# A change to a kernel

A Trainium2 kernel in raw Bass. Each change is traced through the code before it is run; then its result is given, and at the end why.

## The inputs

From the reference program:

~~~python
D_MODEL = 1024
BATCH = 1
SEQ = 512
DEPTH = 2
HEAD_DIM = 64
A_HEADS = 8
A_KV_HEADS = 2
A_GROUP = A_HEADS // A_KV_HEADS
A_WINDOW = 128
A_BLOCK = 128
A_BAND_BLOCKS = 3
B_HEADS = 8
GRID_W = 64
B_MAX_ROWS = 8
B_WIN_C = 16
B_QBLOCK_C = 16
B_KBAND_C = 32
FFN_HIDDEN = -(-8 * D_MODEL // (3 * 256)) * 256
ROPE_THETA = 10000.0
EPS = 1e-6
NEG = -1e30
A_Q_W = A_HEADS * HEAD_DIM
A_KV_W = A_KV_HEADS * HEAD_DIM
B_W = B_HEADS * HEAD_DIM
IN_WIDTHS = [A_Q_W, A_KV_W, A_KV_W, B_W, B_W, B_W, D_MODEL, D_MODEL]
IN_COLS = sum(IN_WIDTHS)
IN_SPLITS = np.cumsum(IN_WIDTHS)[:-1].tolist()
RET_HEADS = 4
RET_HEAD_DIM = 128
RET_WIDTH = RET_HEADS * RET_HEAD_DIM
RET_CHUNK = 128
ROPE_BASE = 10000.0
HGRN_HEADS = 4
HGRN_HEAD_DIM = 128
HGRN_WIDTH = HGRN_HEADS * HGRN_HEAD_DIM
HGRN_CHUNK = 32
CONV_WIDTH = 512
CONV_KERNEL = 31
N_BRANCH = 3
D_FF = 2816
FFN_CONV_KERNEL = 3
ALPHA = (2.0 * DEPTH) ** 0.25
BETA = (8.0 * DEPTH) ** -0.25
LN_EPS = 1e-5
D_IN = sum(IN_SEGMENTS)
def setup_inputs(seed=0):
    out = dict(first_inputs(seed))
    for name, value in second_inputs(seed + 1).items():
        if name != "x":
            out[name + "_2"] = value
    return out
def setup_inputs(seed=0):
    import zlib
    import numpy as np
    out = dict(_drawn_inputs(seed))
    spreads = {}
    factors = {'attn_norm_g': 2.806,
     'q_norm_a': 8.0,
     'k_norm_a': 8.0,
     'sink_a': 8.0,
     'q_norm_b': 6.513,
     'k_norm_b': 6.383,
     'conv_ln_g_2': 2.845,
     'conv_ln_b_2': 2.936}
    for name, (base, spread) in spreads.items():
        noise = np.random.default_rng([zlib.crc32(name.encode()), seed]).standard_normal(out[name].shape)
        drawn = base * np.exp(spread * noise) if base else spread * noise
        out[name] = __import__('jax').numpy.asarray(drawn.astype(out[name].dtype))
    for name, factor in factors.items():
        out[name] = (out[name] * factor).astype(out[name].dtype)
    return out
~~~

## The kernel

This version passes the check below. Parts that the changes do not touch are left out, as marked.

~~~python
import collections
import itertools
import numpy as np
import concourse.bass as bass
from concourse import mybir
P = 128
SEQ = 512
TT = SEQ // P
D = 1024
DC = D // P
DEPTH = 2
PANEL = 2048
RAW_SLOTS = 3
HI_SLOTS = 2
LINE = 256
EPS1 = 1e-6
EPS2 = 1e-5
NEG = -1e30
ALPHA = (2.0 * DEPTH) ** 0.25
FFN_CHUNKS = 22
FFN_PARTS = ((0, 8), (8, 8), (16, 6))
FFN_PANELS = FFN_CHUNKS + 4 * len(FFN_PARTS)
A_HEADS = 8
REL_ROW, REL_ROWS, REL_PAD = 31, 15, 16
CONV_K = 31
LEVELS = (1, 2, 4, 8, 16, 32, 64)
# ... lines 27 to 29 left out
ALU = mybir.AluOpType
ACT = mybir.ActivationFunctionType
# ... lines 32 to 34 left out
def offsets(widths):
    out, at = {}, 0
    for k, w in widths.items():
        out[k] = at
        at += w
    return out, at
# ... lines 41 to 43 left out
LEAD_PANELS, LEAD_SPLIT = 2, 5
X_PARTS = 4
Z_FIRST = ((0, 1), (4, 5), (2, 3))
class Steps:
    def __init__(self, sems, known):
        self.sems, self.known = sems, known
        self.count, self.found = {e: 0 for e in sems}, {}
    def mark(self, eng, *names):
        self.count[eng] += 1
        for name in names:
            assert name not in self.found, name
            self.found[name] = (eng, self.count[eng])
        return self.sems[eng], 1
    def after(self, *name):
        if self.known is None:
            return self.sems["pe"], 1
        eng, count = self.known[name]
        return self.sems[eng], count
class Ring:
    def __init__(self, n, first=0):
        self.n, self.first, self.i, self.owner, self.slot, self.prev = n, first, 0, {}, {}, {}
    def take(self, name):
        s = self.first + self.i % self.n
        self.i += 1
        assert name not in self.slot, name
        self.slot[name], self.prev[name] = s, self.owner.get(s)
        self.owner[s] = name
class Schedule:
    def __init__(self):
        self.items, self.loads, self.splits = [], [], 0
        self.wide, self.small, self.long = Ring(3, 0), Ring(4, 3), Ring(1, 7)
        self.tmp = {}
        self.last_use = {}
        self.planned = []
        self.panels = 0
    def add(self, *item):
        self.items.append(item)
    def load_ahead(self, n):
        while self.panels < min(n + RAW_SLOTS, len(self.planned)):
            src, words = self.planned[self.panels]
            self.loads.append(("w", src, words, self.panels))
            self.panels += 1
    def split_ahead(self, n):
        while self.splits < min(n + 1, len(self.planned)):
            self.round_next()
            self.rest_next()
    def round_next(self):
        self.add("round", self.splits, self.planned[self.splits][1])
    def rest_next(self):
        self.add("rest", self.splits, self.planned[self.splits][1])
        self.splits += 1
    def begin(self, n):
        self.load_ahead(n)
        self.split_ahead(n)
    def bias(self, l, h):
        self.loads.append(("bias", (l, h), 0, None))
    def ada_rows(self, l, j):
        if j == 0:
            self.loads.append(("cond", l, 0, None))
        self.loads.append(("ada", (l, j), 0, None))
# ... lines 104 to 125 left out
                def piece(i=i, cc=cc, job=job, k0=k0):
                    if i == 0 and k0 == 0:
                        self.begin(n)
                    if k0 == 0:
                        self.wide.take(job)
                    self.add("mm", n, width, [(k, cc, job) for k in range(k0, min(nk, k0 + size))], nk, rhs)
                    if i == 0 and k0 == 0:
                        self.split_ahead(n + 1)
                    if then and k0 + size >= nk:
                        then(job)
                yield piece
    def temp(self, ring, n, name):
        self.tmp.setdefault(ring, Ring(n)).take(name)
    def bank(self, job):
        return next(r.slot[job] for r in (self.wide, self.small, self.long) if job in r.slot)
    def before(self, name):
        return next(r.prev[name] for r in (self.wide, self.small, self.long, *self.tmp.values()) if name in r.slot)
def plan_panels(s, per_layer, narrow):
    for l in range(DEPTH):
        for i in range(per_layer):
            s.planned.append((l * per_layer + i, narrow.get(i, PANEL)))
PANELS1, PANELS2, ADA_PANELS = 63, 82, 24
NARROW_WORDS = FFN_PARTS[-1][1] * 256
PROJ_WORDS = 4 * 256
def rms_sum(s, l, w, c):
    if c > 0:
        s.temp("sq", 2, ("sq", l, w, c))
    s.add("ssq", l, w, c)
def rms_chunk(s, l, w, c):
    s.add("h", l, w, c)
    rms_sum(s, l, w, c)
def rms_root(s, l, w):
    s.small.take(("ss", l, w))
    s.add("rstd", l, w)
# ... lines 160 to 182 left out
        def evacuate(c):
            if c == 5 or c >= 14:
                s.temp("vf", 2, ("vf", l, c))
            else:
                s.temp("sq", 2, ("sq", l, c))
                s.temp("qn", 4, ("qn", l, c))
            s.add("evz", l, c)
        def head_sum(c):
            if c == 5 or c >= 14:
                s.small.take(("vt", l, c))
                s.add("vt", l, c)
                return
            s.small.take(("ss", l, c))
            s.temp("rs", 2, ("rs", l, c))
            s.add("ss", l, c)
            if c < 5:
                s.small.take(("rot", l, c))
                s.temp("t1", 2, ("t1", l, c))
                s.add("rot", l, c)
        def head_scale(c):
            if c < 5:
                s.temp("t2", 1, ("t2", l, c))
                s.add("rope", l, c)
            elif 5 < c < 14:
                s.add("scale", l, c)
        def finish(*cs):
            for c in cs:
                head_sum(c)
            for c in cs:
                head_scale(c)
# ... lines 213 to 226 left out
        def gap(pieces=1):
            for _ in range(pieces):
                if todo:
                    todo.pop(0)()
        def paced(slots):
            total, done = len(todo), 0
            for i in range(1, slots + 1):
                while done < -(-total * i // slots):
                    gap()
                    done += 1
                yield
            while True:
                yield
# ... lines 240 to 254 left out
            def then(job):
                evacuate(job[2])
                lag.append(job[2])
                if len(lag) > 1:
                    head_sum(lag[-2])
                if len(lag) > 2:
                    head_scale(lag[-3])
# ... lines 262 to 266 left out
        def bias_pair(g):
            for h in (2 * g, 2 * g + 1):
                s.temp("bm", 2, ("bm", l, h))
                s.add("bias", l, h)
            if g < 7:
                load_bias_pair(g + 1)
        def load_bias_pair(g):
            for h in (2 * g, 2 * g + 1):
                s.temp("bias", 2, ("bias", l, h))
                s.bias(l, h)
# ... lines 277 to 322 left out
    def gated(job):
        s.temp("sg", 2, ("sg", l, br, job[3]))
        s.add("evgate", l, br, job[3])
    def mixed(job):
        c = job[3]
        if br == 0:
            s.temp("ym", 8, ("ym", l, c))
        else:
            s.temp("mt", 2, ("mt", l, br, c))
        s.add("evmix", l, br, c)
# ... lines 333 to 341 left out
def mixer_panels():
    def head(q, k, v, g, i):
        return [("z", (q, i), (k, i)), ("z", (v, i), (g, i))]
    def conv(c):
        return [("z", ("ca", c), ("cb", c))]
    def mixed(br, cg, qs=(0, 1)):
        return [(kind, br, 4 * cg + 2 * q) for q in qs for kind in ("gate", "yp")]
    ret = [head("rq", "rk", "rv", "rg", i) for i in range(4)]
    hgrn = [head("gq", "gf", "gi", "gg", i) for i in range(4)]
    heads = conv(0) + ret[0] + ret[1] + conv(1) + ret[2] + ret[3]
    heads += hgrn[0] + conv(2) + hgrn[1] + hgrn[2] + conv(3) + hgrn[3]
    return heads, mixed(0, 0) + mixed(0, 1) + mixed(1, 0) + mixed(1, 1), mixed(2, 0) + mixed(2, 1)
# ... lines 354 to 366 left out
MIX_FROM = (0, 4, 8)
TAPS_FIRST = (0, 0, 0)
def out_stages(s, n, l, column, between=lambda: None, halfway=None):
    for p in range(4):
        def evict(c):
            s.add("evout", l, c)
            column(c)
        def middle():
            if p == 2:
                halfway()
            evict(2 * p)
# ... lines 378 to 412 left out
            def evict(c):
                s.add("evdown", l, part, c)
                if last and column:
                    column(c)
            def middle():
                if p == 2:
                    halfway()
                evict(2 * p)
# ... lines 421 to 473 left out
        def step():
            group = chain.pop(0) if chain else ()
            for item in group:
                run(item)
            return group
        def gap(free):
            for _ in range(taps_beside(step(), free)):
                if conv:
                    run(conv.pop(0))
        def finish(branch, h):
            while any(item[2:4] == (branch, h) and item[0] not in ("orec", "oend") for group in chain for item in group):
                step()
        def follow(*groups):
            if chain and chain[-1][0][0] == "orec":
                orec, oend = chain.pop()
                groups = groups[:1] + (groups[1] + (orec,), groups[2], groups[3] + (oend,)) + groups[4:]
            chain.extend(groups)
# ... lines 491 to 506 left out
                def item(kind, *more):
                    return (kind, l, b, i, *more)
# ... lines 509 to 518 left out
        def gated(job):
            s.temp("sg", 2, ("sg",) + job[1:])
            s.add("evgate", *job[1:])
        def mixed(job):
            _, _, br, c = job
            if br == 0:
                s.temp("ym", 8, ("ym", l, c))
            else:
                s.temp("mt", 2, ("mt", l, br, c))
            s.add("evmix", l, br, c)
# ... lines 529 to 559 left out
                    then(job)
            else:
                for j, piece in enumerate(s.lazy_product(n, nk, 256, cols, rhs, then)):
                    piece()
                    if l == 0 and i == 1 and j == 0:
                        s.add("setup")
                    if l == 0 and i == 2 and j == 0:
                        s.add("sines")
                    if i <= len(heads + gates):
                        gap(TAPS_FIRST[i] if l == 0 and i < len(TAPS_FIRST) else 3 if kind == "z" else 2)
            n += 1
        out_end, ffn_end = n + 4, n + 4 + FFN_PANELS
        n = out_stages(s, n, l, lambda c: ln_column(s, out_end, l, "mix", c), halfway=lambda: ln_half(s, l, "mix"))
        layer_norm_stages(s, l, "mix", (l, "ffn"))
        if l + 1 < DEPTH:
            s.add("tables", l + 1)
        n = ffn_stages(s, n, l, lambda c: ln_column(s, ffn_end, l, "ffn", c), halfway=lambda: ln_half(s, l, "ffn"))
        layer_norm_stages(s, l, "ffn", (l + 1, "mix") if l + 1 < DEPTH else None)
    return s
def closing_hooks(s, l, w, nk, p, middle):
    if p == 0:
        return {}
    if p < 3:
        return {nk: middle}
    def gathered():
        s.small.take(("mn", l, w))
        s.small.take(("ss", l, w))
        middle()
    def close_six():
        s.add("lngather", l, w)
        s.add("lnsix", l, w)
    return {nk: gathered, nk + nk // 2 + 1: close_six}
def ln_half(s, l, w):
    s.small.take(("mh", l, w))
    s.add("lnhalf", l, w)
SQUARED = (0, 1, 4, 2, 3, 5)
def ln_column(s, n, l, w, c):
    for i in {4: (0, 1), 5: (2, 3)}.get(c, ()):
        s.add("lnc", l, w, i)
    for i in {4: (0, 1, 4), 5: (2, 3, 5), 6: (6,), 7: (7,)}.get(c, ()):
        if i > 0:
            s.temp("lsq", 5, ("lsq", l, w, i))
        s.add("lnsq", l, w, i)
    if c == 5:
        s.add("lnshift", l, w, 6)
        s.add("lnshift", l, w, 7)
    if c == 6:
        s.split_ahead(n)
def layer_norm_stages(s, l, w, after):
    s.temp("rs", 2, ("rs", l, w))
    s.add("lnend", l, w)
    if after:
        s.round_next()
    for k in range(DC):
        if after:
            s.temp("hf", 2, ("hf", *after, k))
# ... lines 616 to 618 left out
    if after:
        s.add("lnlo", *after, DC - 1)
        s.rest_next()
def psum_banks(nc):
    return [nc.psum_tensor(f"bank{b}", [P, 512], F32) for b in range(8)]
class Map:
    def __init__(self, nc, tag, at, end):
        self.nc, self.tag, self.at, self.end = nc, tag, at, end
    def put(self, name, shape, dtype=F32, size=4):
        words = int(np.prod(shape[1:]))
        t = self.nc.alloc_sbuf_tensor_at(f"{name}_{self.tag}", shape, dtype, offset=self.at)
        self.at += (words * size + 31) // 32 * 32
        assert self.at <= self.end, (name, self.at, self.end)
        return t
    def line(self):
        self.at = -(-self.at // LINE) * LINE
    def region(self, nbytes):
        r = Map(self.nc, self.tag, self.at, self.at + nbytes)
        self.at += nbytes
        assert self.at <= self.end, (self.at, self.end)
        return r
    def again(self, start, end):
        return Map(self.nc, self.tag, start, end)
def perm_out(ap):
    return ap.rearrange("p (c r) -> p r c", r=8)
def token_tiles(t):
    if t == 0:
        return (1, 0), 384
    if t == TT - 1:
        return (3, 2), 0
    return (t - 1, t, t + 1), 128
STEPS = tuple((g, t) for g in range(8) for t in range(TT))
HALF = len(STEPS) // 2
def pair(i):
    g, t = STEPS[i]
    return (2 * g, 2 * g + 1), t
class Common:
    def __init__(self, nc, tag, s, steps, keep, mem, landed):
        self.nc, self.tag, self.s, self.steps, self.keep, self.landed = nc, tag, s, steps, keep, landed
        at = mem.at
        self.raw = [mem.put(f"raw{i}", [P, PANEL]) for i in range(RAW_SLOTS)]
        over = mem.again(at, mem.at)
        self.wlo = [over.put(f"wlo{i}", [P, PANEL], R32) for i in range(RAW_SLOTS)]
        self.whi = [mem.put(f"whi{i}", [P, PANEL], R32) for i in range(HI_SLOTS)]
        self.Hhi = mem.put("Hhi", [P, DC, SEQ], R32)
        self.Hlo = mem.put("Hlo", [P, DC, SEQ], R32)
    def reuse(self, eng, name):
        prev = self.s.before(name)
        if prev is not None:
            eng.wait_ge(*self.steps.after("free", prev))
# ... lines 669 to 685 left out
    def split_hi(self, act, n, words):
        act.wait_ge(self.landed[n % RAW_SLOTS], 16 * (n // RAW_SLOTS + 1))
        if n >= HI_SLOTS:
            act.wait_ge(*self.steps.after(*self.s.last_use[n - HI_SLOTS]))
        self.nc.scalar.activation(self.whi[n % HI_SLOTS][:, 0:words], self.raw[n % RAW_SLOTS][:, 0:words],
                                  ACT.Copy).then_inc(*self.steps.mark("act", ("whi", n)))
    def split_lo(self, dve, n, words):
        dve.wait_ge(*self.steps.after("whi", n))
        self.nc.vector.tensor_tensor(self.wlo[n % RAW_SLOTS][:, 0:words], self.raw[n % RAW_SLOTS][:, 0:words],
                                     self.whi[n % HI_SLOTS][:, 0:words].bitcast(F32),
                                     ALU.subtract).then_inc(*self.steps.mark("dve", ("wlo", n)))
    def products(self, pe, seen, n, width, pieces, nk, rhs):
        whi = self.whi[n % HI_SLOTS][:, 0:PANEL].rearrange("p (k n) -> p k n", n=width)
# ... lines 699 to 736 left out
    def out_of(self, job):
        return self.bank[self.s.bank(job)]
    def slot(self, ring, name):
        return self.s.tmp[ring].slot[name]
    def root(self, act, dve, job, rs, scale, eps):
        nc, steps = self.nc, self.steps
        tile = self.rs[self.slot("rs", rs)][:]
        if act is not None:
            self.reuse(act, rs)
            act.wait_ge(*steps.after(*job))
            nc.scalar.activation(tile, self.out_of(job)[:], ACT.Sqrt, bias=self.keep.eps[eps][:, 0:1],
                                 scale=scale).then_inc(*steps.mark("act", ("root",) + rs, ("free", job)))
        if dve is not None:
            dve.wait_ge(*steps.after("root", *rs))
            nc.vector.reciprocal(tile, tile).then_inc(*steps.mark("dve", ("recip",) + rs))
        return tile
def gate_stage(k, act, l, br, c):
    s, steps = k.s, k.steps
    job, sg = ("gate", l, br, c), ("sg", l, br, c)
    act.wait_ge(*steps.after(*job))
    k.reuse(act, sg)
    k.nc.scalar.activation(k.sg[k.slot("sg", sg)][:], k.out_of(job)[:], ACT.Sigmoid)\
        .then_inc(*steps.mark("act", sg, ("free", job)))
# ... lines 760 to 780 left out
def split_stage(k, eng, which, src, hi, lo, ready, name, frees):
    nc, steps = k.nc, k.steps
    if which == "act":
        eng.wait_ge(*steps.after(*ready))
        nc.scalar.activation(hi, src, ACT.Copy).then_inc(*steps.mark("act", ("hi",) + name))
    if which == "pool":
        eng.wait_ge(*steps.after("hi", *name))
        nc.gpsimd.tensor_tensor(lo, src, hi.bitcast(F32), ALU.subtract)\
            .then_inc(*steps.mark("pool", name, ("free", frees)))
def build_tables(nc, dve, act, steps, name, pos_i, inv, tmp, cos, sin, known_pos, parts=(0, 1)):
    TWO_PI = 2.0 * np.pi
# ... lines 792 to 794 left out
    MAGIC = 12582912.0
    ang, n, *rs = tmp
    if dve is not None:
# ... lines 798 to 803 left out
        for f in parts:
# ... lines 805 to 811 left out
            dve.wait_ge(*steps.after(name, f, 1))
            nc.vector.tensor_scalar(n, n, MAGIC, None, ALU.subtract).then_inc(*steps.mark("dve", (name, f, 2)))
            dve.wait_ge(*steps.after(name, f, 2))
            nc.vector.scalar_tensor_tensor(out=r, in0=n, scalar=-C1, in1=ang, op0=ALU.mult, op1=ALU.add)\
# ... lines 816 to 834 left out
    def __init__(self, nc, mem):
        mem.line()
        self.X = mem.put("X", [P, DC, SEQ])
        self.ident = mem.put("ident", [P, P])
        self.ones = mem.put("ones", [P, P])
        self.mod = mem.put("mod", [P, DEPTH, 48])
        self.eps = {EPS1: mem.put("eps1", [P, 1]), EPS2: mem.put("eps2", [P, 1])}
        mem.line()
def block_one(nc, io, known, banks, two):
    from contextlib import ExitStack
    s = schedule_one()
    with ExitStack() as ctx:
        def sem(name):
            return ctx.enter_context(nc.semaphore(name + "_1"))
# ... lines 849 to 859 left out
        k.bank = banks
# ... lines 861 to 871 left out
        QA, KD, VA = mem.put("QA", [P, 4, SEQ]), mem.put("KD", [P, 2, SEQ]), mem.put("VA", [P, TT, P])
# ... lines 873 to 876 left out
        QB, KB, VB = mem.put("QB", [P, 4, SEQ]), mem.put("KB", [P, 4, SEQ]), mem.put("VB", [P, TT, 4 * P])
# ... lines 878 to 884 left out
        k.rs = [qa, mem.put("rs", [P, SEQ])]
        def shared(name, start, count):
            m = mem.again(start, start + count * SEQ * 4)
            return [m.put(f"{name}{i}", [P, SEQ]) for i in range(count)]
# ... lines 889 to 903 left out
        after, mark, slot, reuse = steps.after, steps.mark, k.slot, k.reuse
        X = keep.X
# ... lines 906 to 910 left out
        def vcol(l, name, c=0):
            j = V1[name] + c
            return vec[:, l, j:j + 1]
        def ktile(t):
            return slice(t * P, (t + 1) * P)
        def invert(dve, l, c):
            r = k.rs[slot("rs", ("rs", l, c))][:]
            dve.wait_ge(*after("root", l, c))
            nc.vector.reciprocal(r, r).then_inc(*mark("dve", ("recip", l, c)))
            dve.wait_ge(*after("recip", l, c))
        def scores_of(l, h, t):
            return sc[slot("sc", ("sc", l, h, t))][:, 0:len(token_tiles(t)[0]) * P]
        block = ctx.enter_context(nc.Block())
        @block.sync
        def _(sp):
            def load_bias(l, h):
                reuse(sp, ("bias", l, h))
                base = REL_PAD + (l * 8 + h - A_HEADS) * REL_ROWS * REL_ROW + 7 * REL_ROW - 16
                for r in range(8):
                    src = bass.AP(tensor=d["rel"].tensor, offset=base - REL_ROW * r,
                                  ap=[[1, 16], [REL_ROW, 8], [1, 48]])
                    sp.dma_start(rel[h % 2][r:P:8], src).then_inc(bias_landed[h % 2], 16)
            sp.dma_start(vec[:], d["vec1"]).then_inc(gain_landed, 16)
            def load_x(i):
                cs = slice(i * DC // X_PARTS, (i + 1) * DC // X_PARTS)
                sp.dma_start(X[:, cs], d["x"][:, cs]).then_inc(x_landed[i], 16)
                if i == X_PARTS - 1:
                    for dst, src in ((keep.ones[:], d["ones"]), (keep.eps[EPS1][:], d["eps1"])):
                        sp.dma_start(dst, src).then_inc(const_landed, 16)
            def load_masks():
                sp.dma_start(maskA[:], d["maskA"]).then_inc(mask_landed, 16)
                sp.dma_start(maskB[:], d["maskB"]).then_inc(mask_landed, 16)
            def load_cond(l):
                sp.wait_ge(*after("m", l, DC - 1))
                sp.dma_start(cond[:], d["c"].partition_broadcast(P)).then_inc(cond_landed, 16)
            def load_ada(l, j):
                if j >= 2:
                    sp.wait_ge(*after("mod", l, 2 * (j - 2) + 1))
                if j == 1:
                    sp.wait_ge(*after("cond", l))
                sp.dma_start(ada[j % 2][:], d["wada"][l * ADA_PANELS + j]).then_inc(ada_landed[j % 2], 16)
# ... lines 952 to 997 left out
        def _(act):
# ... lines 999 to 1006 left out
            for kind, *a in s.items:
# ... lines 1008 to 1025 left out
                elif kind == "rstd":
# ... lines 1027 to 1032 left out
                    nc.scalar.activation(RX[:], k.out_of(("ss", l, w))[:], ACT.Sqrt, bias=keep.eps[EPS1][:, 0:1],
                                         scale=1.0 / D).then_inc(*mark("act", ("norm", l, w), ("free", ("ss", l, w))))
                elif kind == "h":
                    l, w, c = a
                    if l > 0 or w == "ffn":
                        act.wait_ge(*after("x", l, w, c))
                    elif c % (DC // X_PARTS) == 0:
                        act.wait_ge(x_landed[c * X_PARTS // DC], 16)
                    nc.scalar.activation(k.Hhi[:, c], X[:, c], ACT.Identity,
                                         scale=vcol(l, "attn_g" if w == "attn" else "ffn_g", c))\
# ... lines 1043 to 1089 left out
                elif kind == "evy":
# ... lines 1091 to 1094 left out
                    if c >= 4:
                        dst = k.Uhi[:, c].rearrange("p (r c) -> p c r", r=8)
                        src = y.rearrange("p (c r) -> p c r", r=8)
                    nc.scalar.activation(dst, src, ACT.Copy).then_inc(*mark("act", ("yhi", l, c)))
                elif kind == "evgate":
                    l, br, c = a
# ... lines 1101 to 1122 left out
        def _(dve):
            for kind, *a in s.items:
# ... lines 1125 to 1136 left out
                elif kind == "rstd":
# ... lines 1138 to 1142 left out
                    dve.wait_ge(*after("norm", l, w))
                    nc.vector.reciprocal(RX[:], RX[:]).then_inc(*mark("dve", ("rnorm", l, w)))
                elif kind == "h":
                    l, w, c = a
# ... lines 1147 to 1269 left out
                elif kind == "soft2":
# ... lines 1271 to 1274 left out
                    if i < HALF:
                        nc.vector.tensor_tensor(den[:, i % 2], den[:, i % 2], es[:, i % 2], ALU.add)\
                            .then_inc(*mark("dve", ("den", l, i)))
                        dve.wait_ge(*after("den", l, i))
                    nc.vector.reciprocal(rec[:, i % 2], den[:, i % 2]).then_inc(*mark("dve", ("rec", l, i)))
                elif kind == "evy":
                    l, c = a
# ... lines 1282 to 1345 left out
        def _(pe):
            seen = set()
            for kind, *a in s.items:
# ... lines 1349 to 1352 left out
                elif kind == "rstd":
# ... lines 1354 to 1356 left out
                    reuse(pe, ("ss", l, w))
                    pe.wait_ge(*after("sqsum", l, w, DC - 1))
                    nc.tensor.matmul(k.out_of(("ss", l, w))[:], keep.ones[:], qa[:], start=True, stop=True)\
                        .then_inc(*mark("pe", ("ss", l, w)))
# ... lines 1361 to 1436 left out
def block_two(nc, io, known, banks, ctx):
    s = schedule_two()
    def sem(name):
        return ctx.enter_context(nc.semaphore(name + "_2"))
# ... lines 1441 to 1446 left out
    k.bank = banks
# ... lines 1448 to 1470 left out
    ON = mem.put("ON", [P, SEQ])
    AT = mem.put("AT", [P, 1280])
    RQ, RK = ([mem.put(f"{n}{i}", [P, SEQ]) for i in range(2)] for n in ("RQ", "RK"))
    k.sq = [mem.put(f"sq{i}", [P, SEQ]) for i in range(2)]
    k.rs = [mem.put(f"rs{i}", [P, SEQ]) for i in range(2)]
# ... lines 1476 to 1481 left out
    TL = mem.again(um.at - SEQ * 4, um.at).put("TL", [P, SEQ])
    hf = [mem.again(ulow + i * SEQ * 4, ulow + (i + 1) * SEQ * 4).put(f"hf{i}", [P, SEQ]) for i in range(2)]
    PAD = CONV_K - 1
# ... lines 1485 to 1501 left out
    after, mark, slot, reuse = steps.after, steps.mark, k.slot, k.reuse
    cq = vf[0]
    X, nv, act_e, ng, nt = keep.X, nc.vector, nc.scalar, nc.gpsimd, nc.tensor
    ring = dict(RQ=RQ, RK=RK, VV=VV, GG=GG, FT=FT, st=st, vf=vf, qf=qf, qr=qr, hf=hf, sq=k.sq, rs=k.rs, fs=fs,
                lsq=k.sq + more_sq, fa=fa, silu=silu, fw=fw, fv=fv)
    NCONST2 = 4
    def buf(name):
        return ring[name[0]][slot(name[0], name)][:]
    def vcol(l, name, c=0):
        j = V2[name] + c
        return vec[:, l, j:j + 1]
    def modcol(l, j):
        return keep.mod[:, l, j:j + 1]
    NORMS = {(0, "mix"): (0, "ln1", 0, 24), (0, "ffn"): (1, "ln2", 1, 0), (1, "mix"): (2, "ln1", 1, 24)}
    def normed(l, w, part, c):
        return coef[:, NORMS[l, w][0], part, c:c + 1]
    def tile(t, n=1):
        return slice(t * P, (t + n) * P)
    def halves(ap, L):
        return ap.rearrange("p (b two l) -> p b two l", two=2, l=L)
    tl_at, at = {}, 0
    for L in LEVELS[1:] + (128,):
        tl_at[L] = at
        at += SEQ // L
    def totals(l, h, L):
        return buf(("FT", l, "h", h)) if L == 1 else TL[:, tl_at[L]:tl_at[L] + SEQ // L]
    def at_col(j):
        return (0, 512, 896, 1152)[j]
    def residual(l, w, c):
        if l == 0 and w == "mix":
            nv.tensor_scalar(X[:, c], X[:, c], ALPHA, None, ALU.mult).then_inc(*mark("dve", ("scaled", l, w, c)))
        else:
            by = (l, "mix") if w == "ffn" else (l - 1, "ffn")
            nv.tensor_scalar(X[:, c], X[:, c], normed(*by, 2, c), normed(*by, 3, c), ALU.mult, ALU.add)\
                .then_inc(*mark("dve", ("scaled", l, w, c)))
    def shift_column(dve, ready, l, w, c):
        dve.wait_ge(*after(*ready))
        dve.wait_ge(*after("mh", l, w))
        names = [("free", ("mh", l, w))] if c == DC - 1 else []
        nv.scalar_tensor_tensor(out=X[:, c], in0=k.out_of(("mh", l, w))[:], scalar=-2.0 / D, in1=X[:, c],
                                op0=ALU.mult, op1=ALU.add).then_inc(*mark("dve", ("xs", l, w, c), *names))
    def sp_lead(sp, n):
        kind, src, words, panel = s.lead_loads[n]
        sp.dma_start(k.raw[panel % RAW_SLOTS][:, 0:words], d["w2"][src, :, 0:words]).then_inc(landed[panel % RAW_SLOTS], 16)
    def sp_work(sp):
        loads = [(vec[:], d["vec2"]), (invt[:], d["inv128"]), (pos_i[:], d["pos2"].partition_broadcast(P)),
                 (center[:], d["center"])]
        assert len(loads) == NCONST2
        for dst, src in loads:
            sp.dma_start(dst, src).then_inc(const_landed, 16)
        k.load_panels(sp, d["w2"])
        for c in range(DC):
            sp.wait_ge(*after("xn", DEPTH - 1, "ffn", c))
            sp.dma_start(d["out"][:, c], X[:, c]).then_inc(out_landed, 16)
        sp.wait_ge(out_landed, 16 * DC)
    def pool_work(pool):
        for kind, *a in s.items:
            if kind == "tables":
                l = a[0]
                if l > 0:
                    pool.wait_ge(*after("xc", l - 1, "mix", DC - 1))
                pool.dma_start(decay[:], d["decay"]).then_inc(table_landed, 16)
                pool.dma_start(level[:], d["level"]).then_inc(table_landed, 16)
            elif kind == "pad":
                l = a[0]
                if l > 0:
                    pool.wait_ge(*after("xr", l - 1, "ffn", DC - 1))
                ng.memset(Up[:, :, 0:PAD], 0.0).then_inc(*mark("pool", ("pad", l)))
            elif kind in ("evout", "evdown") and 1 <= a[-1] <= 3 and (kind == "evout" or a[1] == len(FFN_PARTS) - 1):
# ... lines 1571 to 1588 left out
            elif kind == "lnend":
                l, w = a
                pool.wait_ge(*after("ms", l, w))
                for c in range(1, DC - 1):
                    ng.tensor_tensor(X[:, c], X[:, c], msb[:], ALU.subtract).then_inc(*mark("pool", ("xm", l, w, c)))
            elif kind == "rrot":
                l, b, h, t = a
# ... lines 1596 to 1638 left out
    def act_work(act, items):
        for kind, *a in items:
# ... lines 1641 to 1646 left out
            elif kind == "sines":
                act.wait_ge(const_landed, 16 * NCONST2)
                act.wait_ge(*after("lbdiff"))
                act_e.activation(lb[:, 1], lb[:, 1], ACT.Sigmoid).then_inc(*mark("act", ("lb1",)))
                act_e.activation(oml[:, 1], oml[:, 1], ACT.Sigmoid, scale=-1.0).then_inc(*mark("act", ("oml1",)))
                build_tables(nc, None, act, steps, "tab2", None, None, [t[:] for t in tab_tmp], cos[:], sin[:], None)
            elif kind == "evp":
# ... lines 1654 to 1656 left out
                if t == "ca":
                    act.wait_ge(*after("pad", l))
                    act_e.activation(Up[:, i, PAD:], z, ACT.Copy).then_inc(*mark("act", ("ca", l, i), ("free", job)))
                elif t == "gf":
                    ft, rk = ("FT", l, "h", i), ("RK", l, "h", i)
                    if l == 1 and i == 0:
                        act.wait_ge(*after("oml1"))
                    reuse(act, ft)
                    act_e.activation(buf(ft), z, ACT.Sigmoid).then_inc(*mark("act", ("f sig", l, i)))
                    reuse(act, rk)
                    act_e.activation(buf(rk), z, ACT.Sigmoid, scale=-1.0)\
# ... lines 1668 to 1671 left out
                    act.wait_ge(*after("k sig", l, i))
                    act_e.activation(buf(rk), buf(rk), ACT.Copy, scale=oml[:, l, i:i + 1]).then_inc(*mark("act", rk))
                elif t in ("rq", "rk"):
                    qf_, qr_ = ("qf", l, t, i), ("qr", l, t, i)
                    half = P // 2
                    reuse(act, qr_)
                    act_e.activation(buf(qr_)[0:half], z[half:P], ACT.Copy, scale=-1.0)\
                        .then_inc(*mark("act", ("qr low", l, t, i)))
                    act_e.activation(buf(qr_)[half:P], z[0:half], ACT.Copy).then_inc(*mark("act", qr_))
                    reuse(act, qf_)
                    act_e.activation(buf(qf_), z, ACT.Copy).then_inc(*mark("act", qf_, ("free", job)))
                elif t in ("rv", "gi"):
                    name = ("vf", l, t, i)
                    reuse(act, name)
                    act_e.activation(buf(name), z, ACT.Copy).then_inc(*mark("act", name, ("free", job)))
                else:
                    names = [("st", l, t, i)] + ([("free", job)] if t == "cb" else [])
                    reuse(act, ("st", l, t, i))
                    act_e.activation(buf(("st", l, t, i)), z, ACT.Sigmoid).then_inc(*mark("act", *names))
            elif kind == "vt2":
                l, b, h = a
# ... lines 1693 to 1696 left out
            elif kind in ("rpv", "hpv"):
# ... lines 1698 to 1702 left out
                act_e.activation(buf(("sq", l, b, h)), k.out_of(job)[:], ACT.Square)\
                    .then_inc(*mark("act", ("sq", l, b, h)))
                act_e.activation(ON[:], k.out_of(job)[:], ACT.Copy).then_inc(*mark("act", ("on", l, b, h), ("free", job)))
            elif kind == "oss":
                l, b, h = a
# ... lines 1708 to 1713 left out
            elif kind == "csq":
                l = a[0]
                for c in range(4):
                    act.wait_ge(*after("cc", l, c))
                    reuse(act, ("sq", l, "c", c))
                    act_e.activation(buf(("sq", l, "c", c)), acc[:, c], ACT.Square)\
                        .then_inc(*mark("act", ("sq", l, "c", c)))
            elif kind == "css":
                l = a[0]
                k.root(act, None, ("css", l), ("rs", l), 1.0 / SEQ, EPS2)
            elif kind == "cfin":
                l, c = a
                act.wait_ge(*after("cf1", l, c))
                reuse(act, ("st", l, "cfin", c))
                act_e.activation(buf(("st", l, "cfin", c)), acc[:, c], ACT.Sigmoid, bias=vcol(l, "conv_beta", c))\
                    .then_inc(*mark("act", ("st", l, "cfin", c)))
                if c % 2 == 1:
                    for c in (c - 1, c):
                        split_stage(k, act, "act", acc[:, c], k.Uhi[:, 8 + c], k.Ulo[:, 8 + c], ("cf3", l, c),
                                    ("y", l, 8 + c, "split"), None)
            elif kind == "evgate":
                gate_stage(k, act, *a)
            elif kind == "evmix":
                if a[1:] == [2, 0]:
                    for c in (7, 11):
                        act.wait_ge(*after("y", a[0], c, "split"))
                mix_stage(k, act, "act", a[0], a[1], 2, a[2])
            elif kind == "lnsq":
                l, w, c = a
                dst = qa[:] if c == 0 else buf(("lsq", l, w, c))
                if c > 0:
                    reuse(act, ("lsq", l, w, c))
                act.wait_ge(*after("xc", l, w, c))
                act_e.activation(dst, X[:, c], ACT.Square).then_inc(*mark("act", ("lsq", l, w, c)))
                if c == 6:
                    i = 2 * l + (w == "ffn")
                    act_e.activation(idle_root[:, i:i + 1], keep.eps[EPS2][:, 0:1], ACT.Sqrt)\
                        .then_inc(*mark("act", ("root table", l, w)))
            elif kind == "lnend":
                l, w = a
                mn, rs = k.out_of(("mn", l, w))[:], ("rs", l, w)
                act.wait_ge(*after("mn", l, w))
                act_e.activation(m2[:], mn, ACT.Square, scale=1.0 / D).then_inc(*mark("act", ("m2", l, w)))
                act_e.activation(msb[:], mn, ACT.Copy, scale=1.0 / D).then_inc(*mark("act", ("ms", l, w), ("free", ("mn", l, w))))
                act.wait_ge(*after("var", l, w))
                act_e.activation(buf(rs), buf(rs), ACT.Sqrt, bias=keep.eps[EPS2][:, 0:1])\
                    .then_inc(*mark("act", ("root", l, w)))
            elif kind == "lnx":
                l, w, c, to = a
                act.wait_ge(*after("xr", l, w, c))
                if to:
                    act_e.activation(k.Hhi[:, c], X[:, c], ACT.Identity, bias=normed(l, w, 1, c),
                                     scale=normed(l, w, 0, c)).then_inc(*mark("act", ("hi", "h", *to, c)))
                    reuse(act, ("hf", *to, c))
                    act_e.activation(buf(("hf", *to, c)), X[:, c], ACT.Identity, bias=normed(l, w, 1, c),
                                     scale=normed(l, w, 0, c)).then_inc(*mark("act", ("hf", *to, c)))
                else:
                    act_e.activation(X[:, c], X[:, c], ACT.Identity, bias=vcol(l, "ln2_b", c),
                                     scale=vcol(l, "ln2_g", c)).then_inc(*mark("act", ("xn", l, w, c)))
            elif kind == "evfg" or kind == "evfu":
                l, c = a[0], a[-1]
                job, dst, ch = (("fg", l, c), ("fa", l, c), c) if kind == "evfg" else (("fu", l, c), ("fw", l, c), 22 + c)
                act.wait_ge(*after(*job))
                reuse(act, dst)
                act_e.activation(buf(dst), k.out_of(job)[:], ACT.Identity, bias=vcol(l, "fconv_b", ch),
                                 scale=vcol(l, "fconv_w", 3 * ch + 2)).then_inc(*mark("act", dst))
                if kind == "evfg":
                    act.wait_ge(*after("ft", l, "fa", c, 0))
                    reuse(act, ("fs", l, c))
                    act_e.activation(buf(("fs", l, c)), buf(dst), ACT.Sigmoid).then_inc(*mark("act", ("fs", l, c)))
                else:
                    u = c - FFN_PARTS[a[1]][0]
                    split_stage(k, act, "act", buf(("fv", l, c)), k.Uhi[:, u], k.Ulo[:, u], ("fv", l, c),
                                ("u", l, c), None)
    def dve_work(dve, items):
        for kind, *a in items:
            if kind == "rest":
                k.split_lo(dve, *a)
            elif kind == "setup":
# ... lines 1793 to 1795 left out
                j0, j1 = V2["lb0"], V2["lb1"]
                nv.tensor_tensor(lb[:, 1], vec[:, 0, j1:j1 + 4], vec[:, 0, j0:j0 + 4], ALU.subtract)\
                    .then_inc(*mark("dve", ("lbd0",)))
                nv.tensor_tensor(oml[:, 1], vec[:, 0, j1:j1 + 4], vec[:, 0, j0:j0 + 4], ALU.subtract)\
                    .then_inc(*mark("dve", ("lbdiff",)))
                for (l, w), (j, ln, to, m) in NORMS.items():
                    g, b = (vec[:, l, V2[ln + x]:V2[ln + x] + 8] for x in ("_g", "_b"))
                    scale, shift = keep.mod[:, to, m + 8:m + 16], keep.mod[:, to, m:m + 8]
                    nv.tensor_tensor(coef[:, j, 0], g, scale, ALU.mult).then_inc(*mark("dve", ("coef", j, 0)))
                    nv.tensor_tensor(coef[:, j, 1], b, scale, ALU.mult).then_inc(*mark("dve", ("coef", j, 1)))
                    nv.tensor_scalar(coef[:, j, 2], g, ALPHA, None, ALU.mult).then_inc(*mark("dve", ("coef", j, 2)))
                    nv.tensor_scalar(coef[:, j, 3], b, ALPHA, None, ALU.mult).then_inc(*mark("dve", ("coef", j, 3)))
# ... lines 1808 to 1861 left out
            elif kind == "cfin":
                l, c = a
                dve.wait_ge(*after("recip", "rs", l))
                names = [("cf1", l, c)] + ([("free", ("rs", l))] if c == 3 else [])
                nv.scalar_tensor_tensor(out=acc[:, c], in0=acc[:, c], scalar=vcol(l, "conv_g", c), in1=buf(("rs", l)),
# ... lines 1867 to 1908 left out
            elif kind == "oend":
                l, b, h = a
                rs = ("rs", l, b, h)
                dve.wait_ge(*after("on2", l, b, h))
                dve.wait_ge(*after("recip", *rs))
                nv.tensor_tensor(ON[:], ON[:], buf(rs), ALU.mult)\
                    .then_inc(*mark("dve", ("on3", l, b, h), ("free", rs)))
            elif kind == "level" or kind == "cross":
# ... lines 1917 to 1930 left out
                L = LEVELS[i - 1] if kind == "level" else (128, 256)[i]
# ... lines 1932 to 1982 left out
                    ready, name = ("xs", l, w, c), ("xc", l, w, c)
                dve.wait_ge(*after(*ready))
                dve.wait_ge(*after(*job))
                nv.scalar_tensor_tensor(out=X[:, c], in0=k.out_of(job)[:], scalar=g, in1=X[:, c], op0=ALU.mult,
                                        op1=ALU.add).then_inc(*mark("dve", name, ("free", job)))
            elif kind == "lnshift":
                l, w, c = a
                ready = ("xp", l, 1, c)
                if w == "mix":
                    ready = ("scaled", l, w, c)
                    residual(l, w, c)
                shift_column(dve, ready, l, w, c)
            elif kind == "lnc":
                l, w, c = a
                if c == 0:
                    dve.wait_ge(*after("sx", l, w, 3))
                nv.scalar_tensor_tensor(out=X[:, c], in0=k.out_of(("mh", l, w))[:], scalar=-2.0 / D, in1=X[:, c],
                                        op0=ALU.mult, op1=ALU.add).then_inc(*mark("dve", ("xc", l, w, c)))
            elif kind == "lnend":
                l, w = a
                rs = ("rs", l, w)
                reuse(dve, rs)
                dve.wait_ge(*after("m2", l, w))
                dve.wait_ge(*after("ss", l, w))
                nv.scalar_tensor_tensor(out=buf(rs), in0=k.out_of(("ss", l, w))[:], scalar=1.0 / D, in1=m2[:],
                                        op0=ALU.mult, op1=ALU.subtract)\
                    .then_inc(*mark("dve", ("var", l, w), ("free", ("ss", l, w))))
                dve.wait_ge(*after("ms", l, w))
                nv.tensor_tensor(X[:, 0], X[:, 0], msb[:], ALU.subtract).then_inc(*mark("dve", ("xm", l, w, 0)))
                dve.wait_ge(*after("root", l, w))
                nv.reciprocal(buf(rs), buf(rs)).then_inc(*mark("dve", ("recip", l, w)))
            elif kind == "lnx":
                l, w, c, to = a
                if c == 0:
                    dve.wait_ge(*after("recip", l, w))
                if c == DC - 1:
                    nv.tensor_tensor(X[:, c], X[:, c], msb[:], ALU.subtract).then_inc(*mark("dve", ("xm", l, w, c)))
                dve.wait_ge(*after("xm", l, w, c))
                names = [("xr", l, w, c)] + ([("free", ("rs", l, w))] if c == DC - 1 else [])
                nv.tensor_tensor(X[:, c], X[:, c], buf(("rs", l, w)), ALU.mult).then_inc(*mark("dve", *names))
            elif kind == "lnlo":
                l, w, c = a
                dve.wait_ge(*after("hf", l, w, c))
                nv.tensor_tensor(k.Hlo[:, c], buf(("hf", l, w, c)), k.Hhi[:, c].bitcast(F32), ALU.subtract)\
                    .then_inc(*mark("dve", ("h", l, w, c), ("free", ("hf", l, w, c))))
            elif kind == "evfg" or kind == "evfu":
                l, c = a[0], a[-1]
                job, dst, ch = (("fg", l, c), ("fa", l, c), c) if kind == "evfg" else (("fu", l, c), ("fw", l, c), 22 + c)
                y, z = buf(dst), k.out_of(job)
                dve.wait_ge(*after(*dst))
                for tap in (1, 0):
                    sh = 2 - tap
                    names = [("ft", l, dst[0], c, tap)] + ([("free", job)] if tap == 0 else [])
                    nv.scalar_tensor_tensor(out=y[:, sh:], in0=z[:, 0:SEQ - sh], scalar=vcol(l, "fconv_w", 3 * ch + tap),
                                            in1=y[:, sh:], op0=ALU.mult, op1=ALU.add).then_inc(*mark("dve", *names))
                    dve.wait_ge(*after("ft", l, dst[0], c, tap))
                if kind == "evfg":
                    reuse(dve, ("silu", l, c))
                    dve.wait_ge(*after("fs", l, c))
                    nv.tensor_tensor(buf(("silu", l, c)), y, buf(("fs", l, c)), ALU.mult)\
                        .then_inc(*mark("dve", ("silu", l, c), ("free", ("fs", l, c)), ("free", dst)))
                else:
                    reuse(dve, ("fv", l, c))
                    dve.wait_ge(*after("silu", l, c))
                    nv.tensor_tensor(buf(("fv", l, c)), y, buf(("silu", l, c)), ALU.mult)\
                        .then_inc(*mark("dve", ("fv", l, c), ("free", ("silu", l, c)), ("free", dst)))
    def pe_work(pe):
        seen = set()
        for kind, *a in s.items:
# ... lines 2052 to 2169 left out
            elif kind == "lnend":
# ... lines 2171 to 2173 left out
                nt.matmul(k.out_of(mn)[:], keep.ones[:], X[:, 7], start=False, stop=True, skip_group_check=True)\
                    .then_inc(*mark("pe", mn))
                pe.wait_ge(*after("lsq", l, w, 7))
                nt.matmul(k.out_of(ss)[:], keep.ones[:], buf(("lsq", l, w, 7)), start=False, stop=True,
# ... lines 2178 to 2181 left out
        def _(sp):
            sp_work(sp)
        @block.gpsimd
        def _(pool):
            pool_work(pool)
        @block.scalar
        def _(act):
            act_work(act, s.items)
        @block.vector
        def _(dve):
            dve_work(dve, s.items)
        @block.tensor
        def _(pe):
            pe_work(pe)
        return steps.found
    return BlockTwo(sp_lead, lambda act, c: act_work(act, s.lead[c]), lambda dve, c: dve_work(dve, s.lead[c]), run)
def constants():
# ... lines 2199 to 2201 left out
    def rotation(half):
        m = np.zeros((P, P), np.float32)
        for p in range(P):
            if p % (2 * half) < half:
                m[p + half, p] = -1.0
            else:
                m[p - half, p] = 1.0
        return m
    center = (np.eye(P) - 1.0 / P).astype(np.float32)
    def inv(half):
        f = np.power(np.float32(10000.0), -np.arange(half, dtype=np.float32) / np.float32(half)).astype(np.float32)
        return np.tile(f, P // half)[:, None].copy()
# ... lines 2214 to 2230 left out
def panel(w, rows, cols):
    nk, width = (rows[1] - rows[0]) // P, P * len(cols)
    part = w[rows[0]:rows[1]].reshape(nk, P, -1, P)[:, :, list(cols)]
    out = np.zeros((P, PANEL), np.float32)
    out[:, 0:nk * width] = part.transpose(1, 0, 2, 3).reshape(P, nk * width)
    return out
def rows_of(w, p):
    return np.ascontiguousarray(w[:, 2 * p * P:2 * (p + 1) * P].T.reshape(2, P, D).transpose(1, 0, 2))
def columns(v):
    return np.ascontiguousarray(v.reshape(-1, P).T)
def ffn_panels(gate_cols, up_cols, gate, up, down, out):
    for u0, nu in FFN_PARTS:
        for j in range(nu // 2):
            cs = (u0 + 2 * j, u0 + 2 * j + 1)
            out.append(panel(gate, (0, D), [c + gate_cols for c in cs]))
            out.append(panel(up, (0, D), [c + up_cols for c in cs]))
        for p in range(4):
            out.append(panel(down, (u0 * P, (u0 + nu) * P), (2 * p, 2 * p + 1)))
# ... lines 2249 to 2271 left out
    def both(v):
        return np.concatenate([v, v])[:, None]
# ... lines 2274 to 2292 left out
def declare(nc, arrays):
    d = {name: nc.dram_tensor(f"in_{name}", v.shape, mybir.dt.from_np(v.dtype), kind="ExternalInput").ap()
         for name, v in arrays.items()}
    d["out"] = nc.dram_tensor("out", (P, DC, SEQ), F32, kind="ExternalOutput").ap()
    return d
# ... lines 2298 to 2310 left out
def kernel(**inputs):
    import concourse.bacc as bacc
    from concourse.bass_utils import run_bass_kernel_spmd as run
    arrays = lay_out(inputs)
    def new():
        return bacc.Bacc("TRN2", target_bir_lowering=False, num_devices=1)
    known = program(new(), arrays, None)
    nc = new()
    program(nc, arrays, known)
    r = run(nc, [{f"in_{name}": v for name, v in arrays.items()}], core_ids=[0])
    out = r.results[0]["out"]
    return out.transpose(1, 0, 2).reshape(D, SEQ).T[None]
~~~

## The check

Each version is built for the chip and then run in the instruction-level simulator with its race detector on. The run must end, and the outputs must be finite and agree with the reference within bounds. A version can fail by a data race, a semaphore race, a deadlock, NaN or inf, wrong values, a read of memory that it has not written, or a refusal by the build. The simulator fills memory that was never written with NaN and refuses most reads of bytes that still belong to an earlier tile. The race detector takes semaphore waits and drains, with what follows from them, as order. Queue order serves between TensorE's matmuls and transposes, except in the row-tile case below; on another engine it does not order a compute instruction's write after an earlier compute instruction's read, whatever the distance. It also counts as data races, when nothing orders them, two engines on one PSUM bank and 32-partition quadrant, reads included; two matmuls from different row tiles of one tiling mode into one bank and quadrant; and two Pool instructions in which different Q7 cores both read or both write the same 16 partitions, the cores being counted from each operand's start partition. A wait on an engine's compute instruction covers its earlier compute instructions. Most reads of SBUF or PSUM bytes last written under another tensor's name are refused, padding included.

## Change 1, to the kernel above

~~~diff
--- before.py
+++ after.py
@@ -584,6 +584,7 @@
     def gathered():
         s.small.take(("mn", l, w))
         s.small.take(("ss", l, w))
+        s.small.take(("rb", l, w))
         middle()
     def close_six():
         s.add("lngather", l, w)
@@ -1540,6 +1541,9 @@
         names = [("free", ("mh", l, w))] if c == DC - 1 else []
         nv.scalar_tensor_tensor(out=X[:, c], in0=k.out_of(("mh", l, w))[:], scalar=-2.0 / D, in1=X[:, c],
                                 op0=ALU.mult, op1=ALU.add).then_inc(*mark("dve", ("xs", l, w, c), *names))
+    def center_column(l, w, c, *names):
+        nv.scalar_tensor_tensor(out=X[:, c], in0=k.out_of(("mn", l, w))[:], scalar=-1.0 / D, in1=X[:, c],
+                                op0=ALU.mult, op1=ALU.add).then_inc(*mark("dve", ("xm", l, w, c), *names))
     def sp_lead(sp, n):
         kind, src, words, panel = s.lead_loads[n]
         sp.dma_start(k.raw[panel % RAW_SLOTS][:, 0:words], d["w2"][src, :, 0:words]).then_inc(landed[panel % RAW_SLOTS], 16)
@@ -1754,7 +1758,7 @@
                 mn, rs = k.out_of(("mn", l, w))[:], ("rs", l, w)
                 act.wait_ge(*after("mn", l, w))
                 act_e.activation(m2[:], mn, ACT.Square, scale=1.0 / D).then_inc(*mark("act", ("m2", l, w)))
-                act_e.activation(msb[:], mn, ACT.Copy, scale=1.0 / D).then_inc(*mark("act", ("ms", l, w), ("free", ("mn", l, w))))
+                act_e.activation(msb[:], mn, ACT.Copy, scale=1.0 / D).then_inc(*mark("act", ("ms", l, w)))
                 act.wait_ge(*after("var", l, w))
                 act_e.activation(buf(rs), buf(rs), ACT.Sqrt, bias=keep.eps[EPS2][:, 0:1])\
                     .then_inc(*mark("act", ("root", l, w)))
@@ -2008,18 +2012,19 @@
                                         op0=ALU.mult, op1=ALU.subtract)\
                     .then_inc(*mark("dve", ("var", l, w), ("free", ("ss", l, w))))
                 dve.wait_ge(*after("ms", l, w))
-                nv.tensor_tensor(X[:, 0], X[:, 0], msb[:], ALU.subtract).then_inc(*mark("dve", ("xm", l, w, 0)))
+                center_column(l, w, 0)
                 dve.wait_ge(*after("root", l, w))
-                nv.reciprocal(buf(rs), buf(rs)).then_inc(*mark("dve", ("recip", l, w)))
+                reuse(dve, ("rb", l, w))
+                nv.reciprocal(k.out_of(("rb", l, w))[:], buf(rs)).then_inc(*mark("dve", ("recip", l, w), ("free", rs)))
             elif kind == "lnx":
                 l, w, c, to = a
                 if c == 0:
                     dve.wait_ge(*after("recip", l, w))
                 if c == DC - 1:
-                    nv.tensor_tensor(X[:, c], X[:, c], msb[:], ALU.subtract).then_inc(*mark("dve", ("xm", l, w, c)))
+                    center_column(l, w, c, ("free", ("mn", l, w)))
                 dve.wait_ge(*after("xm", l, w, c))
-                names = [("xr", l, w, c)] + ([("free", ("rs", l, w))] if c == DC - 1 else [])
-                nv.tensor_tensor(X[:, c], X[:, c], buf(("rs", l, w)), ALU.mult).then_inc(*mark("dve", *names))
+                names = [("xr", l, w, c)] + ([("free", ("rb", l, w))] if c == DC - 1 else [])
+                nv.tensor_tensor(X[:, c], X[:, c], k.out_of(("rb", l, w))[:], ALU.mult).then_inc(*mark("dve", *names))
             elif kind == "lnlo":
                 l, w, c = a
                 dve.wait_ge(*after("hf", l, w, c))
~~~

### Trace

1. The hunks in order.
- `gathered` gains `s.small.take(("rb", l, w))`, one more job in `Ring(4, 3)`, which is PSUM banks 3 to 6.
- A new helper `center_column` does `X[:, c] += mn * (-1/D)`, reading the `mn` bank on VectorE and marking `("xm", l, w, c)`.
- ScalarE's `msb` copy loses the mark `("free", ("mn", l, w))`.
- DVE `lnend`: column 0 is centred from PSUM. The reciprocal writes the `rb` bank instead of the `rs` buffer, preceded by `reuse(dve, rb)`, and now marks `("free", rs)`.
- DVE `lnx`: column 7 is centred from `mn` and frees it. The scaling reads `rb`, and its last column frees `rb` instead of `rs`.

2. Ring arithmetic. Call the last four small jobs of a mixer a, b, c, d. `ln_half` takes `mh` (previous owner a), and `gathered` takes `mn` (b), `ss` (c) and `rb` (d). The four names occupy four different banks, so `mn`, `ss` and `rb` never alias during one norm. For "ffn" in the same layer, if no small job lies between, `mh` follows mix `mh`, `mn` follows mix `mn`, `ss` follows mix `ss`, and `rb` follows mix `rb`. In layer 1's mixer the first four small jobs follow the layer 0 "ffn" names in the same way. The bodies of `ffn_stages` and `schedule_two` are partly left out; any small job there would only rotate the owners, each of which is reached through `before`.

3. Does every new predecessor have a "free" mark? `mh` is freed in `shift_column` at `c == DC - 1`. `ln_column` adds the two `lnshift` items after the `lnc` items, so that instruction comes behind the other printed DVE reads of `mh`, and a wait on it covers the earlier ones. `ss` is freed at `("var", l, w)`. `mn` is now freed by `center_column(l, w, c, ("free", ("mn", l, w)))`, and `rb` by the last `xr`. Under the old three-name sequence, job d was followed by the "ffn" `mh`, so its mark was already required. No missing key in `known` follows.

4. Is any name marked twice, tripping `assert name not in self.found`? `("free", mn)` leaves ScalarE and appears once, at column 7. `("free", rs)` leaves `lnx` and appears once, at the reciprocal, where `rs = ("rs", l, w)` is the same tuple. `("xm", l, w, c)` is marked by DVE for 0 and 7 and by Pool for `range(1, DC - 1)`, which is 1 to 6. Every name remains unique. The added `reuse` contains only a wait, so it shifts no count between the two program passes.

5. The `mn` bank: PE writes, ScalarE reads twice, then DVE reads. The Trainium skill's PSUM page makes two engines on one bank and quadrant a collision even for two reads. DVE waits `after("ms", l, w)` before column 0, and `ms` is ScalarE's second and last read. ScalarE itself waited on `after("mn", l, w)`, whose mark is on the matmul with `stop=True`. PE write, both ScalarE reads and DVE column 0 are thereby in one chain. At column 7 the same earlier wait still holds, and no further ScalarE read of `mn` is printed. The next owner waits for column 7's mark, later than the former ScalarE mark, and that covers column 0 as well. Both new reads close.

6. `X[:, 0]` and `X[:, 7]` as in-place destinations. PE reads `X[:, 7]` in the final `mn` matmul, and ScalarE's squares of the columns are items before `lnend`. Waiting on `ms` covers the earlier ScalarE instructions and, through `mn`, the earlier PE ones. The next instruction for each column, `xr`, has `dve.wait_ge(*after("xm", l, w, c))`, so the same-engine read is held by a semaphore.

7. The `rb` bank: write after d's use. `reuse(dve, ("rb", l, w))` waits on `("free", d)` before the reciprocal. Could d be freed only after `lnend`, giving a deadlock? The mixer's small jobs feed the `y` columns that the mix products need. The out projection follows those, and `lnend` needs the sums of its outputs through `m2` and `ss`. So d's consumers precede `lnend` in data as well as in items. For the "ffn" norm, with the owners of step 2, the predecessor is mix `rb`, freed by an earlier DVE item. The exact name of d is in left-out lines, but no printed dependency runs from `lnend` back to its release.

8. The `rb` bank: read after write. At `lnx` with `c == 0` DVE waits on `after("recip", l, w)`, which is the reciprocal's own completion. Columns 0 to 7 then read it in queue order behind that satisfied wait. The bytes read are [128, 512] fp32, all written by the reciprocal from the whole `rs` buffer. The bank's tensor is the same `bank{b}` object, so the name does not change. A later matmul writer waits on `("free", rb)` at column 7, which covers the seven earlier reads. ScalarE and Pool have no access to this bank in the printed lines.

9. Stale accumulate bits in `rb`'s bank. A VectorE write neither sets nor clears `has_written`, says the skill's PSUM page. Would a following group add to the reciprocal? It would only if that group's first matmul lacked `start=True`. The bank already carried matmul data before each new owner, so the bit state a later group meets is of the same kind: bits set by an earlier matmul. The first matmuls of `mh`, `mn` and `ss` are left out; nothing in the diff touches them.

10. Early release of `rs`. The buffer is written by `var`, rooted in place by ScalarE, then read by the reciprocal after `after("root", l, w)`. No `xr` reads `buf(rs)` any more, so freeing it at the reciprocal is after its last read. The next owner in the two-slot ring waits on that mark.

11. Legality. Centring has `in0` in PSUM and `in1` in SBUF; scaling has `X` in SBUF and `rb` in PSUM. That is one PSUM tensor input each, within the limit the skill states. The reciprocal's PSUM output is fp32, a four-byte write. All operands start at partition 0 and have 512 columns. One bank holds exactly 512 fp32, and no SBUF is added.

12. Values. The old form was `X - Copy(mn / D)`; the new one is `mn * (-1/D) + X`. With D = 1024 the factor is a power of two, so the two agree. Columns 1 to 6 still use `msb` on Pool, which cannot read PSUM and is left unchanged. The reciprocal holds the same values in another memory.

13. Cycles through the later `mn` release. Column 7's `xr` and centring need `ms`, `recip` and earlier DVE work. None needs a PE job of the next stage. PE waiting on `("free", mn)` for a later small job, added after `layer_norm_stages`, is therefore satisfiable.

14. Weighing. No fault was found in ownership, marks, ordering, legality or values. The riskiest new access is the reciprocal's write to `rb`'s bank, because job d is in left-out lines; `reuse(dve, ("rb", l, w))` closes it. Next is DVE's read of `mn` beside ScalarE, closed by `dve.wait_ge(*after("ms", l, w))`. The forecast is a pass.

Verdict before the run: it passes the check (chance of passing: 89 in 100).

### Result

The version passed the check. It also gave the right result on a Trainium2 chip.

## Why change 1 passed

A near version failed with a data race:

~~~text
PsumBankConflict: PSUM bank conflict (core 0): DVE READ(bank6) and the earlier Activation READ(bank6) both use PSUM bank 6, partitions 0-31, and nothing orders them: the earlier instruction is Activation instruction #948 and engine DVE is only synchronized with Activation instructions through #947.
Prior Instruction I-15066 : ACT Activation out=[dt.float32@msb_b2_121_set:[[512, 128], [1, 512]]] in=[dt.float32@bank6_set:[[512, 128], [1, 512]], 0, 0.0009765625, 0] func=ActivationFunctionType.Copy  update:S[act_steps_2]++1
[cut]
~~~

From that version to this one:

~~~diff
--- before.py
+++ after.py
@@ -2012,4 +2012,5 @@
                                         op0=ALU.mult, op1=ALU.subtract)\
                     .then_inc(*mark("dve", ("var", l, w), ("free", ("ss", l, w))))
+                dve.wait_ge(*after("ms", l, w))
                 center_column(l, w, 0)
                 dve.wait_ge(*after("root", l, w))
~~~

The riskiest place is the bank that holds `mn`. Before the change only ScalarE read it in the printed code, and DVE subtracted the SBUF copy `msb`. Now `center_column` makes DVE read the same bank that ScalarE reads twice, for `m2` and then for `msb`.

Two engines on one PSUM bank and quadrant conflict even when both read. The checker's message says so, and the PSUM page of the Trainium skill agrees.

`dve.wait_ge(*after("ms", l, w))`, ahead of `center_column(l, w, 0)`, keeps it right, because `ms` marks ScalarE's last printed read of the bank. The near version lacks exactly that wait. Its earlier DVE wait on `("m2", l, w)`, before `var`, reaches only the first ScalarE read. That fits the message: DVE is synchronized through #947, and #948 is the `Copy` into `msb_b2_121_set` from bank6 with scale 0.0009765625, which is 1/1024.

Column 7 comes later on DVE and lies behind the same wait. It carries `("free", ("mn", l, w))`, so a later owner of the bank also waits for DVE. The new `rb` bank is held by `reuse(dve, ("rb", l, w))` before the reciprocal, by the wait on `recip` before the scaling, and by the release at the last column.

The trace in hindsight. The forecast was right. Step 5 decided it: it asked whether DVE's read of `mn` could meet ScalarE's two reads, and closed that with the wait on `ms`, the line whose absence fails in the near version. Step 7 rested on left-out lines for who owns job d, and step 9 on the left-out first matmuls of later groups. Steps 2 and 3 were conditional on no small job lying between the norms. The simulator pass does not name those owners, but it shows that no fault came of them, and the chip run gave the right result as well.

To carry over. When an operand moves from an SBUF copy to the PSUM bank it was copied from, check that the new reader waits for the other engine's last read of that bank, since two reads also conflict, and that the bank's release moves to the new last reader.
